# A change to a kernel

A Trainium2 kernel in raw Bass. Each change is traced through the code before it is run; then its result is given, and at the end why.

## The inputs

From the reference program:

~~~python
D_MODEL = 1024
BATCH = 1
SEQ = 1024
DEPTH = 1
DEC_BATCH = 8
DEC_SEQ = 4
PAST_LEN = 1024
PAGE_SIZE = 128
D_MIX = D_MODEL
MLA_HEADS = 8
QK_NOPE_DIM = 64
QK_ROPE_DIM = 32
QK_HEAD_DIM = QK_NOPE_DIM + QK_ROPE_DIM
V_HEAD_DIM = 64
Q_LORA_RANK = 256
KV_LORA_RANK = 128
MLA_WIDTH = MLA_HEADS * V_HEAD_DIM
RET_HEADS = 8
RET_DK = 64
RET_DV = 64
RET_WIDTH = RET_HEADS * RET_DV
RET_CHUNK = 128
ROPE_THETA = 10000.0
QUERY_BLOCK = 128
IN_SIZES = (Q_LORA_RANK, KV_LORA_RANK, QK_ROPE_DIM, RET_HEADS * RET_DK, RET_HEADS * RET_DK, RET_HEADS * RET_DV, RET_WIDTH)
D_IN = sum(IN_SIZES)
PEER_KEYS = 128
PEER_EXPERTS = PEER_KEYS * PEER_KEYS
PEER_HEADS = 8
PEER_QDIM = 256
PEER_TOPK = 16
PEER_BLOCK = 256
EPS = 1e-6
kernel_name = "hymba_mla_retnet_peer_step"
_drawn_inputs = setup_inputs
def setup_inputs(seed: int = 0) -> dict:
    key = jax.random.key(seed)
    ks = jax.random.split(key, 24)
    n_pages = PAST_LEN // PAGE_SIZE
    n_used = DEC_BATCH * n_pages
    n_pool = n_used + n_used // 4
    def nrm(k, shape, scale):
        return jax.random.normal(k, shape, jnp.float32) * scale
    def gain(k, shape):
        return 1.0 + 0.02 * jax.random.normal(k, shape, jnp.float32)
    page_table = jax.random.permutation(ks[0], n_pool)[:n_used].reshape(DEC_BATCH, n_pages).astype(jnp.int32)
    return {
        'x_prompt': nrm(ks[1], (BATCH, SEQ, D_MODEL), 1.0),
        'x_sample': nrm(ks[2], (DEC_BATCH, DEC_SEQ, D_MODEL), 1.0),
        'cache_kv_latent': nrm(ks[3], (DEPTH, n_pool, PAGE_SIZE, KV_LORA_RANK), 1.0),
        'cache_k_rope': nrm(ks[4], (DEPTH, n_pool, PAGE_SIZE, QK_ROPE_DIM), 1.0),
        'state_ret': nrm(ks[5], (DEPTH, DEC_BATCH, RET_HEADS, RET_DK, RET_DV), 0.5),
        'page_table': page_table,
        'attn_norm_w': gain(ks[6], (DEPTH, D_MODEL)),
        'w_in': nrm(ks[7], (DEPTH, D_MODEL, D_IN), D_MODEL ** -0.5),
        'q_a_norm_w': gain(ks[8], (DEPTH, Q_LORA_RANK)),
        'w_uq': nrm(ks[9], (DEPTH, Q_LORA_RANK, MLA_HEADS * QK_HEAD_DIM), Q_LORA_RANK ** -0.5),
        'q_norm_w': gain(ks[10], (DEPTH, QK_HEAD_DIM)),
        'kv_a_norm_w': gain(ks[11], (DEPTH, KV_LORA_RANK)),
        'w_ukv': nrm(ks[12], (DEPTH, KV_LORA_RANK, MLA_HEADS * (QK_NOPE_DIM + V_HEAD_DIM)), KV_LORA_RANK ** -0.5),
        'k_norm_w': gain(ks[13], (DEPTH, QK_HEAD_DIM)),
        'ret_norm_w': gain(ks[14], (DEPTH, RET_WIDTH)),
        'w_o': nrm(ks[15], (DEPTH, D_MIX, D_MODEL), D_MIX ** -0.5),
        'ffn_norm_w': gain(ks[16], (DEPTH, D_MODEL)),
        'w_peer_q': nrm(ks[17], (DEPTH, D_MODEL, PEER_HEADS * PEER_QDIM), D_MODEL ** -0.5),
        'peer_sub_keys1': nrm(ks[18], (DEPTH, PEER_KEYS, PEER_QDIM // 2), (PEER_QDIM // 2) ** -0.5),
        'peer_sub_keys2': nrm(ks[19], (DEPTH, PEER_KEYS, PEER_QDIM // 2), (PEER_QDIM // 2) ** -0.5),
        'peer_u': nrm(ks[20], (DEPTH, PEER_EXPERTS, D_MODEL), D_MODEL ** -0.5),
        'peer_v': nrm(ks[21], (DEPTH, PEER_EXPERTS, D_MODEL), 0.3),
    }
def setup_inputs(seed=0):
    import zlib
    import numpy as np
    out = dict(_drawn_inputs(seed))
    spreads = {}
    factors = {'q_a_norm_w': 8.0,
     'q_norm_w': 7.205,
     'k_norm_w': 8.0,
     'ret_norm_w': 3.692,
     'ffn_norm_w': 2.708}
    for name, (base, spread) in spreads.items():
        noise = np.random.default_rng([zlib.crc32(name.encode()), seed]).standard_normal(out[name].shape)
        drawn = base * np.exp(spread * noise) if base else spread * noise
        out[name] = __import__('jax').numpy.asarray(drawn.astype(out[name].dtype))
    for name, factor in factors.items():
        out[name] = (out[name] * factor).astype(out[name].dtype)
    return out
~~~

## The kernel

This version passes the check below. Parts that the changes do not touch are left out, as marked.

~~~python
from contextlib import ExitStack
import concourse.bass as bass
from concourse import mybir
ALU = mybir.AluOpType
ACT = mybir.ActivationFunctionType
F32 = mybir.dt.float32
I32 = mybir.dt.int32
U32 = mybir.dt.uint32
AX_X = mybir.AxisListType.X
P = 128
D = 1024
DC = D // P
TILES = 8
ST = 32
SEQS, STEPS = 8, 4
PAGES = 8
H = 8
NOPE, ROPE = 64, 32
QK = NOPE + ROPE
QR, KVR = 256, 128
LAT = QR + KVR + ROPE
K = 16
SLOTS = H * K
GROUPS, GS = 4, 32
# ... lines 25 to 30 left out
EPS = 1e-6
SCALE = QK ** -0.5
# ... lines 33 to 35 left out
        self.eng, self.sem, self.n, self.last = eng, sem, 0, None
    def done(self, instruction):
        instruction.then_inc(self.sem, 1)
        self.n += 1
        self.last = (self.sem, self.n)
    def raises(self, instruction, sem, value):
        instruction.then_inc(sem, 1)
        self.last = (sem, value)
    def wait(self, behind=0):
        if self.last is None:
            return
        sem, value = self.last
        if behind:
            assert sem is self.sem
            if value > behind:
                self.eng.wait_ge(sem, value - behind)
        else:
            self.eng.wait_ge(sem, value)
# ... lines 54 to 59 left out
def over(ap, axis, shape):
    return ap.unsqueeze(axis).to_broadcast(shape)
def hybrid_decoder_step(nc, x_prompt, x_sample, cache_latent, cache_rope, state, page_table,
# ... lines 63 to 69 left out
    with ExitStack() as ctx:
        def sb(name, shape, dt=F32):
            return ctx.enter_context(nc.sbuf_tensor(name, shape, dt))
        def sem(name):
            return ctx.enter_context(nc.semaphore(name))
        ps = ctx.enter_context(nc.psum_tensor("ps", [P, 8, 512], F32))
        acc = ps[:, 0:2, :]
        def bank(i, n=P, w=512):
            return ps[0:n, 2 + i, 0:w]
        ident = sb("ident", [P, P])
# ... lines 80 to 82 left out
        k_wb = sb("k_wb", [P, QK])
# ... lines 84 to 91 left out
        ptab = sb("ptab", [1, SEQS * PAGES], I32)
# ... lines 93 to 97 left out
        mix = sb("mix", [P, D])
        ss = sb("ss", [P, 4])
        lat = sb("lat", [P, LAT])
        latn = sb("latn", [P, QR + KVR])
        latT = sb("latT", [P, 3, P])
# ... lines 103 to 105 left out
        rq = sb("rq", [P, 512])
        rk = sb("rk", [P, 512])
        rv = sb("rv", [P, 512])
        rg = sb("rg", [P, 512])
        th = sb("th", [P, 512])
        R = sb("R", [P, 4, 64])
        root_x = sb("root_x", [P, 72])
        root_y = sb("root_y", [P, 72])
        root_t = sb("root_t", [P, 72])
# ... lines 115 to 117 left out
        sums = sb("sums", [P, H])
        xn = sb("xn", [P, 2, D])
# ... lines 120 to 129 left out
        arena = sb("arena", [P, 4352])
        junk = arena[:, 3072:4096]
        junk_lat = arena[:, 4096:4352]
        qbuf = arena[:, 0:768].rearrange("p (h d) -> p h d", h=H)
# ... lines 134 to 161 left out
        h_cur = sb("h_cur", [P, D])
# ... lines 163 to 166 left out
        coefs = sb("coefs", [P, SLOTS])
        dec_in = table[:, :].rearrange("p (h i) -> p h i", h=H)
        uq = wbuf[:, N_IN % 2].rearrange("p c n -> p (c n)")[:, 0:2 * 768].rearrange("p (c n) -> p c n", c=2)
# ... lines 170 to 200 stand in the diff
        same_s = table[:, 576:584]
# ... lines 202 to 207 stand in the diff
        w_in_buf = [sem("w_even_in"), sem("w_odd_in")]
# ... lines 209 to 252 left out
        gate_in = sem("gate_in")
# ... lines 254 to 258 left out
        dot_done = sem("dot_done")
# ... lines 260 to 262 left out
        acc_set = sem("acc_set")
# ... lines 264 to 268 left out
        y_stored = sem("y_stored")
# ... lines 270 to 273 left out
        s_cnew_in = sem("s_cnew_in")
# ... lines 275 to 278 left out
        s_ql_ready = sem("s_ql_ready")
        s_cross_ps = sem("s_cross_ps")
        s_cross_taken = sem("s_cross_taken")
        s_vexp = sem("s_vexp")
# ... lines 283 to 290 stand in the diff
        kn_ps = sem("kn_ps")
# ... lines 292 to 303 stand in the diff
        s_oT = sem("s_oT")
        N_CONST = 16
        PROJECT = [3, 3, 3, 3, 3, 5]
        QKV = [4, 4, 4, 3]
        ATTEND = [4] * H + [5, 5]
        OUT = [5, 5, 5, 3]
        PEER = [[2, 2], [2, 2], [2, 1], [2, 2], [2, 2], [1, 2], [2, 2], [1, 2], [2, 2]]
        TURN_OVER = 4
        def sites():
            bounds = []
            for t in range(TILES + 1):
                at = (t - 1) * SLOTS + sum(sum(two) for two in PEER[TURN_OVER:])
                if t < TILES:
# ... lines 317 to 323 stand in the diff
                    at += n
                    bounds.append(max(at, 0))
            assert at == SLOTS * TILES, at
# ... lines 327 to 342 left out
        def _(sp):
            for dst, src in ((ident, eye), (attn_wc, attn_w), (qa_wc, qa_w),
# ... lines 345 to 350 left out
                sp.dma_start(dst[:], src).then_inc(const_in, 16)
            def load_tile(t):
                if t:
                    sp.wait_ge(h_moved, t)
# ... lines 355 to 370 left out
            def load_mask(t):
                sp.wait_ge(inner_ready, t + 1)
                sp.dma_start(table[:, 0:(t + 1) * P], mask_rows[:, (TILES - 1 - t) * P:TILES * P]).then_inc(mask_in, 16)
            def front(t):
# ... lines 375 to 382 left out
                sp.wait_ge(scores_ready, H * (t + 1))
                sp.dma_start(table[:], ffn_w.partition_broadcast(P)).then_inc(ffn_in, 16)
# ... lines 385 to 389 left out
            def store_y(t):
                sp.wait_ge(y_ready, t + 1)
                if t < TILES:
                    y = y_prompt[t * P:(t + 1) * P, :].rearrange("(a q) d -> q a d", a=4)
                    sp.dma_start(y, ybuf[:]).then_inc(y_stored, 16)
                else:
                    y = y_sample.rearrange("(m c) d -> c m d", c=4)
                    for c in range(4):
                        sp.dma_start(y[c], ybuf[32 * c:32 * c + 8]).then_inc(y_stored, 16)
            load_tile(0)
            for t in range(TILES):
# ... lines 401 to 434 stand in the diff
            store_y(TILES - 1)
            store_y(TILES)
            sp.wait_ge(y_stored, 16 * (TILES + 4))
            sp.wait_ge(lat_stored, 32 * (TILES + 1))
            sp.wait_ge(s_R_stored, 16 * 32)
            sp.wait_ge(R_stored, 16)
        @block.gpsimd
        def _(pool):
            pool.iota(iota16[:], [[1, K]], channel_multiplier=0, allow_small_or_imprecise_dtypes=True).then_inc(const_set, 1)
            pool.memset(Z[:], 0.0).then_inc(const_set, 1)
            def u_rows(t, k):
# ... lines 446 to 448 left out
                if i >= U_RING:
                    pool.wait_ge(dot_done, i - U_RING + 1)
                of = 1 if t == TILES else t % 2
# ... lines 452 to 455 left out
            def v_rows(t, g, j):
# ... lines 457 to 459 left out
                at = g * GS + (j if t == TILES else (j % 4) * 8 + j // 4)
# ... lines 461 to 477 left out
        def _(pe):
# ... lines 479 to 668 left out
            def prompt_front(t, slots):
# ... lines 670 to 673 left out
                    slots()
# ... lines 675 to 730 stand in the diff
                queries(t, n)
                pe.wait_ge(rg_ready, t + 1)
                pe.wait_ge(s_q_ready, 1)
# ... lines 734 to 742 stand in the diff
                                   start=True, stop=True)
                mm.then_inc(s_ql_ps, 1)
                slots()
                pe.wait_ge(s_ql_ready, 1)
# ... lines 747 to 757 left out
                for h in range(H):
# ... lines 759 to 764 left out
                    pe.matmul(ps[a:a + 64, 7, :], kd[0:n, h * 64:(h + 1) * 64],
# ... lines 766 to 775 stand in the diff
                mm.then_inc(piece_done, 1)
# ... lines 777 to 801 left out
        def _(act):
            own = Steps(act, act_s)
            def gelu(t, g):
                act.wait_ge(dot_done, t * SLOTS + (g + 1) * GS)
                at = slice(g * GS, (g + 1) * GS)
# ... lines 807 to 964 left out
            def prompt_front(t, slots):
# ... lines 966 to 973 left out
                for s in range(H + 2):
# ... lines 975 to 997 stand in the diff
                own.raises(q_squares(t, n), squares, 4 * t + 3)
# ... lines 999 to 1007 stand in the diff
# ... lines 1008 to 1016 left out
            act.activation(xn[:, 1, 512:1024], bank(1), ACT.Copy).then_inc(xn_spread, 1)
# ... lines 1018 to 1023 left out
        def _(dve):
            own = Steps(dve, vec)
            def do(instruction_of, *args, behind=0, **kwargs):
                own.wait(behind)
                own.done(instruction_of(*args, **kwargs))
# ... lines 1029 to 1036 stand in the diff
                    do(dve.tensor_tensor, z, y, y, ALU.mult)
                    do(dve.scalar_tensor_tensor, out=z, in0=z, scalar=-0.5, in1=x, op0=ALU.mult, op1=ALU.mult)
                    do(dve.scalar_tensor_tensor, out=y, in0=z, scalar=1.5, in1=y, op0=ALU.add, op1=ALU.mult)
            def make_coefs(t, g):
                at = slice(g * GS, (g + 1) * GS)
# ... lines 1042 to 1046 left out
            def expert_slots(done, upto):
                for i in range(done, upto):
# ... lines 1049 to 1053 left out
                    dve.tensor_tensor_reduce(u, u, xn[:, 1 if t == TILES else t % 2], 1.0, 0.0, ALU.mult, ALU.add,
                                             dots[:, k:k + 1]).then_inc(dot_done, 1)
            def hand_numbers(t, g):
                if t >= 2 and g == 0:
                    dve.wait_ge(v_done, SLOTS * (t - 1))
                at = slice(g * GS, (g + 1) * GS)
                do_signal(handed, group_no(t, g) + 1, dve.transpose, codesT[:, t % 2, at], codes[:, t % 2, at])
            def hand_sample():
# ... lines 1062 to 1064 left out
                for j in range(4):
                    of = slice(32 * j, 32 * j + 32)
# ... lines 1067 to 1070 left out
            def turned_copy(t, j, n, scale):
                dve.wait_ge(turned, 3 * t + j + 1)
                src, dst = bank(0).rearrange("p (c q) -> p c q", c=4)[:, :, 0:n], xT[:, 0:4, 0:n]
# ... lines 1074 to 1082 left out
            def rotate(dst, src, cos, sin, tmp, shape, signal=None):
                half = shape[-1] // 2
                do(dve.tensor_tensor, tmp, src, cos, ALU.mult)
                do(dve.tensor_tensor, dst[:, :, 0:half], src[:, :, half:], sin[:, :, 0:half], ALU.mult, behind=1)
                do(dve.tensor_tensor, dst[:, :, half:], src[:, :, 0:half], sin[:, :, half:], ALU.mult, behind=2)
                if signal:
                    do_signal(*signal, dve.tensor_tensor, dst, dst, tmp, ALU.add)
                else:
                    do(dve.tensor_tensor, dst, dst, tmp, ALU.add)
            def heads(ap, d=64):
                return ap.rearrange("p (h d) -> p h d", d=d)
            def half(ap, a):
                return ap.rearrange("p (r a) d -> p a r d", a=2)[:, a]
# ... lines 1096 to 1310 left out
            def sample_queries():
# ... lines 1312 to 1314 left out
                do(dve.tensor_reduce, ms8[0:n, 0:8], heads(sqq[0:n], QK), AX_X, ALU.add)
                do(dve.tensor_scalar, root_x[0:n, 0:8], ms8[0:n, 0:8], 1.0 / QK, EPS, ALU.mult, ALU.add)
# ... lines 1317 to 1338 stand in the diff
                for g, b in ((0, 0), (1, 5)):
                    src = heads(bank(b, n), P)[:, :, 0:n]
                    dmat = half(dec_in_s[0:n].rearrange("p (h i) -> p h i", h=H), g)
                    own.wait()
# ... lines 1343 to 1365 left out
                do_signal(o_taken, t + 1, dve.tensor_tensor, oret[0:n], bank(1, n), crossv[0:n], ALU.add)
                group_mean(n)
# ... lines 1368 to 1415 stand in the diff
                sample_queries()
# ... lines 1417 to 1425 stand in the diff
# ... lines 1426 to 1441 left out
            dve.wait_ge(v_done, SLOTS * TILES - GS)
# ... lines 1443 to 1446 left out
def shape_constants():
    import numpy as np
    f = np.float32
    def rope(pos, width):
        half = width // 2
# ... lines 1452 to 1455 left out
    pos = np.concatenate([np.arange(TILES * P), TILES * P + np.tile(np.arange(STEPS), SEQS)])
    rope_rows = np.concatenate([rope(pos, ROPE), rope(pos, 64)], 1)
# ... lines 1458 to 1464 stand in the diff
        diff = i[None, :] - i[:, None]
        return np.where(diff[None] >= 0, np.exp(lg[:, None, None] * np.maximum(diff, 0)[None]), 0).astype(f)
# ... lines 1467 to 1471 left out
    same = (seq[:, None] == np.arange(SEQS)[None, :]).astype(f)
# ... lines 1473 to 1477 left out
    out = dict(
# ... lines 1479 to 1481 left out
        s_decay_in=s_in.reshape(ST, H * ST), s_decay_cross=np.exp(lg[None, :, None] * (s[:, None, None] + 1)) * same[:, None, :],
# ... lines 1483 to 1511 left out
        cache_latent=np.asarray(cache_kv_latent)[0], cache_rope=np.asarray(cache_k_rope)[0],
# ... lines 1513 to 1528 left out
        args.append(nc.dram_tensor(name, a.shape, mybir.dt.from_np(a.dtype), kind="ExternalInput").ap())
    for name, shape in outs.items():
        args.append(nc.dram_tensor(name, shape, F32, kind="ExternalOutput").ap())
# ... lines 1532 to 1537 left out
~~~

## The check

Each version is built for the chip and then run in the instruction-level simulator with its race detector on. The run must end, and the outputs must be finite and agree with the reference within bounds. A version can fail by a data race, a semaphore race, a deadlock, NaN or inf, wrong values, a read of memory that it has not written, or a refusal by the build. The simulator fills memory that was never written with NaN and refuses most reads of bytes that still belong to an earlier tile.

## Change 1, to the kernel above

~~~diff
--- before.py
+++ after.py
@@ -170,31 +170,38 @@
         ukv = wbuf[:, (N_IN + 1) % 2].rearrange("p c n -> p (c n)")
         uk, uv = ukv[:, 0:512], ukv[:, 512:1024]
         kflat = kT[:, :, :].rearrange("p h k -> p (h k)")
-        pg = kflat[:, 0:2560].rearrange("p (b j c) -> p b j c", b=2, j=PAGES)
-        cT = kflat[:, 2560:3584]
-        kpT = kflat[:, 3584:4608]
-        sqn = kflat[:, 4608:5632].rearrange("p (b c) -> p b c", b=2)
-        kp2 = kflat[:, 5632:6144].rearrange("p (j c) -> p j c", j=PAGES)
-        kpt = kflat[:, 6144:6400].rearrange("p (j c) -> p j c", j=PAGES)
-        sT = kflat[:, 6400:6688]
-        pT = kflat[:, 6688:6976]
-        prob = kflat[:, 6976:8004]
+        BATCH = 4
+        PG_RING = 6
+        pg = [kflat[:, KVR * PAGES * i:KVR * PAGES * (i + 1)] for i in range(PG_RING - 1)] + [xn[:, 0, :]]
+        cT = kflat[:, 5120:7168].rearrange("p (b c) -> p b c", b=2)
+        kpT = kflat[:, 7168:7680].rearrange("p (b c) -> p b c", b=2)
+        kp = kflat[:, 7680:7936]
+        kpt = kflat[:, 7936:8192]
+        qp4 = kflat[:, 5120:6144]
+        raw_rows = [arena[:, 1536:1792], arena[:, 1792:2048]] + [a[:, i * 256:(i + 1) * 256] for a in (rv, rg, th) for i in range(2)]
+        sqn = [rq, rk]
+        sT = arena[:, 0:1152].rearrange("p (j b c) -> p j b c", j=PAGES + 1, b=BATCH)
+        prob = arena[:, 1152:2180]
+        pT = arena[:, 2304:3456]
+        ss_k = arena[:, 3456:4032].rearrange("p (a b c) -> p a b c", a=2, b=BATCH)
+        root_s = (arena[:, 4032:4320], mix[:, 0:288], lat[:, 0:288])
         vflat = vN[:, :, :].rearrange("p t c -> p (t c)")
         Rs = vflat[:, 0:2048].rearrange("p (r b v) -> p r b v", r=4, b=SEQS)
         QT = vflat[:, 2048:2304].rearrange("p (b h s) -> p b h s", b=SEQS, h=H)
-        QPT = vflat[:, 2304:2560].rearrange("p (b h s) -> p b h s", b=SEQS, h=H)
+        QPT = h_cur[:, :].rearrange("p (q b h s) -> p q b h s", q=4, b=SEQS, h=H)
         OL = vflat[:, 2560:2816].rearrange("p (h b s) -> p h b s", h=H, b=SEQS)
         qnT = vflat[:, 2816:2944].rearrange("p (r t) -> p r t", r=4)
         kp2n = vflat[:, 2944:3008]
         kpTn = vflat[:, 3008:3040]
-        ss_k = vflat[:, 3040:3112]
+        ss_new = vflat[:, 3040:3104]
         rpages = vflat[:, 3112:3624].rearrange("p (j c) -> p j c", j=PAGES)
         ol = vflat[:, 3624:3752]
-        qp = vflat[:, 3752:4008]
+        kpw8 = vflat[:, 3752:4008]
         s4 = vflat[:, 4008:4012]
         mask4 = vflat[:, 4012:4016]
         ones32 = vflat[:, 4016:4024]
         smx = vflat[:, 4024:4032]
+        ss_raw = vflat[:, 4032:4048].rearrange("p (b j) -> p b j", b=2)
         dec_in_s = table[:, 640:896]
         wkT = table[:, 0:512].rearrange("p (r l) -> p r l", r=4)
         cross_s = table[:, 512:576].rearrange("p (h b) -> p h b", h=H)
@@ -202,6 +209,8 @@
         dec_state_s = table[:, 584:588]
         dec_k_s = table[:, 588:596]
         cnew = xT[0:STEPS]
+        def page(b, j):
+            return pg[b % PG_RING][:, j * KVR:(j + 1) * KVR]
         const_in = sem("const_in")
         const_set = sem("const_set")
         tile_in = sem("tile_in")
@@ -283,8 +292,10 @@
         s_R_ps = sem("s_R_ps")
         s_R_ready = sem("s_R_ready")
         s_R_stored = sem("s_R_stored")
-        pages_in = [sem("pages_even_in"), sem("pages_odd_in")]
-        kp2_ready = sem("kp2_ready")
+        latents_in = [sem(f"latents_in_{i}") for i in range(PG_RING)]
+        raw_in = [sem(f"raw_in_{i}") for i in range(SEQS // 2)]
+        s_free = sem("s_free")
+        kp_ready = sem("kp_ready")
         pageT_ps = sem("pageT_ps")
         cT_ready = sem("cT_ready")
         kpT_ready = sem("kpT_ready")
@@ -292,12 +303,14 @@
         kn_sq = sem("kn_sq")
         kn_taken = sem("kn_taken")
         sT_ps = sem("sT_ps")
+        sT_copied = sem("sT_copied")
         sT_ready = sem("sT_ready")
         s_ps = sem("s_ps")
         s_max = sem("s_max")
         s_prob = sem("s_prob")
         s_pT_ps = sem("s_pT_ps")
-        s_pT = sem("s_pT")
+        s_pT_a = sem("s_pT_a")
+        s_pT_b = sem("s_pT_b")
         s_o_ps = sem("s_o_ps")
         s_o = sem("s_o")
         s_oT_ps = sem("s_oT_ps")
@@ -317,7 +330,7 @@
                     sizes = PROJECT + QKV + ATTEND + OUT
                     before, after = sum(PEER[:TURN_OVER], []), sum(PEER[TURN_OVER:], [])
                 else:
-                    sizes = PROJECT + [8, 8] + [7] * SEQS + OUT + [0] * len(sum(PEER, []))
+                    sizes = PROJECT + [8, 8] + [4] * SEQS + [4] * 6 + OUT + [0] * len(sum(PEER, []))
                     before, after = [SLOTS * TILES - at - sum(sizes)], []
                     assert before[0] >= 0
                 for n in sizes + before + after:
@@ -401,34 +414,44 @@
                 front(t)
             for dst, src in ((cross_s[0:ST], s_decay_cross), (same_s[0:ST], s_same),
                              (dec_state_s, s_decay_state), (dec_k_s[0:ST], s_decay_k),
-                             (dec_in_s[0:ST], s_decay_in), (rpages, rope_pages), (mask4[0:ST], mask_new)):
+                             (dec_in_s[0:ST], s_decay_in), (rpages, rope_pages), (mask4, mask_new)):
                 sp.dma_start(dst, src).then_inc(s_const_in, 16)
             for r in range(4):
                 for b in range(SEQS):
                     sp.dma_start(Rs[:, r, b, :], state[b, 2 * r:2 * r + 2].rearrange("h k v -> (h k) v")).then_inc(s_state_in, 16)
-            def load_pages(b):
-                if b >= 2:
-                    sp.wait_ge(s_o, b - 1)
+            def page_no(b, j):
+                return sp.value_load(ptab[0:1, b * PAGES + j:b * PAGES + j + 1], min_val=0, max_val=cache_latent.shape[0] - 1)
+            def load_latents(b):
                 for j in range(PAGES):
-                    page = sp.value_load(ptab[0:1, b * PAGES + j:b * PAGES + j + 1], min_val=0,
-                                         max_val=cache_latent.shape[0] - 1)
-                    sp.dma_start(pg[:, b % 2, j, 0:KVR], cache_latent[bass.ds(page, 1)].rearrange("o p c -> (o p) c")).then_inc(pages_in[b % 2], 16)
-                    sp.dma_start(pg[:, b % 2, j, KVR:], cache_rope[bass.ds(page, 1)].rearrange("o p c -> (o p) c")).then_inc(pages_in[b % 2], 16)
-            load_pages(0)
-            load_pages(1)
+                    sp.dma_start(page(b, j), cache_latent[bass.ds(page_no(b, j), 1)].rearrange("o p c -> (o p) c")).then_inc(latents_in[b % PG_RING], 16)
+            def load_raw(b):
+                for j in range(PAGES):
+                    sp.dma_start(raw_rows[b][:, j * ROPE:(j + 1) * ROPE],
+                                 cache_rope[bass.ds(page_no(b, j), 1)].rearrange("o p c -> (o p) c")).then_inc(raw_in[b // 2], 16)
+            for b in range(PG_RING - 1):
+                load_latents(b)
             for w in range(O_0):
                 load_piece(TILES, w)
             store_y(TILES - 2)
+            sp.wait_ge(gate_in, TILES)
+            for b in range(2):
+                load_raw(b)
+            sp.wait_ge(dot_done, SLOTS * (TILES - 1))
+            load_latents(PG_RING - 1)
             store_latents(TILES, lat_sample, pe_sample, ST)
             for b in range(SEQS):
                 sp.dma_start(cnew[:, b, :], latn[b * STEPS:(b + 1) * STEPS, QR:QR + KVR]).then_inc(s_cnew_in, 16)
+            sp.wait_ge(s_free, 1)
             for b in range(2, SEQS):
-                load_pages(b)
+                load_raw(b)
             sp.wait_ge(s_R_ready, 4)
             for b in range(SEQS):
                 for r in range(4):
                     sp.dma_start(R_sample[b, 2 * r:2 * r + 2].rearrange("h k v -> (h k) v"), Rs[:, r, b, :]).then_inc(s_R_stored, 16)
             sp.dma_start(R_prompt.rearrange("(r h) k v -> (h k) r v", h=2), R[:]).then_inc(R_stored, 16)
+            sp.wait_ge(s_o, 1)
+            for b in range(PG_RING, SEQS):
+                load_latents(b)
             sp.dma_start(table[:], ffn_w.partition_broadcast(P)).then_inc(ffn_in, 16)
             for w in range(O_0, PIECES):
                 load_piece(TILES, w)
@@ -675,56 +698,78 @@
                 out(t, P, slots)
                 for s in range(H + 1):
                     peer(t, s, P, slots)
-            def sample_sequence(b):
-                pe.wait_ge(pages_in[b % 2], 16 * 2 * PAGES * (b // 2 + 1))
-                pe.wait_ge(kp2_ready, b + 1)
+            def pages_turn(b):
+                pe.wait_ge(latents_in[b % PG_RING], 16 * PAGES * (b // PG_RING + 1))
+                pe.wait_ge(kp_ready, b + 1)
                 if b:
-                    pe.wait_ge(s_oT, b)
+                    pe.wait_ge(cT_ready, b)
+                    pe.wait_ge(kpT_ready, b)
                 for j in range(PAGES):
-                    pe.transpose(ps[:, 2 + j // 4, (j % 4) * P:(j % 4 + 1) * P], pg[:, b % 2, j, 0:KVR], ident[:])
-                for j in range(PAGES):
-                    mm = pe.transpose(ps[0:64, 4 + j // 4, (j % 4) * P:(j % 4 + 1) * P], kp2[:, j, :], ident[:])
+                    pe.transpose(ps[:, 2 + j // 4, (j % 4) * P:(j % 4 + 1) * P], page(b, j), ident[:])
+                for q in range(2):
+                    mm = pe.transpose(ps[:, 4, q * P:(q + 1) * P], kp[:, q * P:(q + 1) * P], ident[:])
                 mm.then_inc(pageT_ps, 1)
+            def key_norms(b):
                 pe.wait_ge(cT_ready, b + 1)
-                pe.wait_ge(kpT_ready, b + 1)
                 for j in range(PAGES + 1):
                     m = (PAGES + 1) * b + j
                     if m >= 2:
                         pe.wait_ge(kn_sq, m - 1)
-                    lhs = cT[:, j * P:(j + 1) * P] if j < PAGES else latT[:, 2, b * STEPS:(b + 1) * STEPS]
+                    lhs = cT[:, b % 2, j * P:(j + 1) * P] if j < PAGES else latT[:, 2, b * STEPS:(b + 1) * STEPS]
                     n = P if j < PAGES else STEPS
                     pe.matmul(ps[0:n, 6 + m % 2, :], lhs, uk, start=True, stop=True).then_inc(kn_ps, 1)
+            def page_scores(b):
+                pe.wait_ge(kpT_ready, b + 1)
+                if b:
+                    pe.wait_ge(sT_copied, b)
+                q = QT[:, b].rearrange("p h s -> p (h s)")
                 for j in range(PAGES + 1):
                     n = P if j < PAGES else STEPS
-                    c = cT[:, j * P:(j + 1) * P] if j < PAGES else latT[:, 2, b * STEPS:(b + 1) * STEPS]
-                    k = kpT[:, j * P:(j + 1) * P] if j < PAGES else kpTn[:, b * STEPS:(b + 1) * STEPS]
-                    q = QT[:, b].rearrange("p h s -> p (h s)")
-                    qr = QPT[:, b].rearrange("p h s -> p (h s)")
-                    pe.matmul(ps[0:n, 2, j * 32:(j + 1) * 32], c, q, start=True, stop=False)
-                    pe.matmul(ps[0:n, 2, j * 32:(j + 1) * 32], k[0:32], qr[0:32], start=False, stop=True)
+                    c = cT[:, b % 2, j * P:(j + 1) * P] if j < PAGES else latT[:, 2, b * STEPS:(b + 1) * STEPS]
+                    k = kpT[:, b % 2, (j // 4) * P:(j // 4 + 1) * P] if j < PAGES else kpTn[0:32, b * STEPS:(b + 1) * STEPS]
+                    qr = QPT[:, j % 4, b] if j < PAGES else QPT[0:32, 0, b]
+                    pe.matmul(ps[0:n, 5, j * 32:(j + 1) * 32], c, q, start=True, stop=False)
+                    mm = pe.matmul(ps[0:n, 5, j * 32:(j + 1) * 32], k, qr.rearrange("p h s -> p (h s)"), start=False, stop=True)
+                mm.then_inc(sT_ps, 1)
+            def batch_softmax(i, slots):
+                pe.wait_ge(sT_ready, i + 1)
+                pe.wait_ge(kn_sq, (PAGES + 1) * (5 if i == 0 else SEQS))
+                for j in range(PAGES):
+                    pe.transpose(ps[:, 6 + j // 4, (j % 4) * P:(j % 4 + 1) * P], sT[:, j].rearrange("p b c -> p (b c)"), ident[:])
+                pe.transpose(ps[:, 5, 304:304 + STEPS], sT[0:STEPS, PAGES].rearrange("p b c -> p (b c)"),
+                             ident[0:STEPS, 0:STEPS]).then_inc(s_ps, 1)
+                slots()
+                pe.wait_ge(s_prob, i + 1)
+                for j in range(PAGES):
+                    pe.transpose(ps[:, 6 + j // 4, (j % 4) * P:(j % 4 + 1) * P], prob[:, j * P:(j + 1) * P], ident[:])
+                pe.transpose(ps[0:STEPS, 5, 0:P], prob[:, 1024:1028], ident[:]).then_inc(s_pT_ps, 1)
+                slots()
+                pe.wait_ge(s_pT_a, i + 1)
+                pe.wait_ge(s_pT_b, i + 1)
+                if i == 0:
+                    pe.wait_ge(s_cnew_in, 16 * SEQS)
                 for j in range(PAGES + 1):
                     n = P if j < PAGES else STEPS
-                    k = kpT[:, j * P:(j + 1) * P] if j < PAGES else kpTn[:, b * STEPS:(b + 1) * STEPS]
-                    mm = pe.matmul(ps[0:n, 3, j * 8:(j + 1) * 8], k[32:64], ones32[32:64], start=True, stop=True)
-                mm.then_inc(sT_ps, 1)
-                pe.wait_ge(sT_ready, b + 1)
-                for j in range(PAGES):
-                    pe.transpose(ps[0:32, 4 + j // 4, (j % 4) * P:(j % 4 + 1) * P], sT[:, j * 32:(j + 1) * 32], ident[:])
-                pe.wait_ge(kn_sq, (PAGES + 1) * (b + 1))
-                pe.transpose(ps[0:32, 6, 0:STEPS], sT[0:STEPS, 256:288], ident[0:STEPS, 0:STEPS]).then_inc(s_ps, 1)
-                pe.wait_ge(s_prob, b + 1)
-                for j in range(PAGES):
-                    pe.transpose(ps[:, 2, j * 32:(j + 1) * 32], prob[0:32, j * P:(j + 1) * P], ident[0:32, 0:32])
-                pe.transpose(ps[0:STEPS, 2, 256:288], prob[0:32, 1024:1028], ident[0:32, 0:32]).then_inc(s_pT_ps, 1)
-                pe.wait_ge(s_pT, b + 1)
-                if b == 0:
-                    pe.wait_ge(s_cnew_in, 16 * SEQS)
-                for j in range(PAGES):
-                    pe.matmul(ps[0:32, 3, 0:KVR], pT[:, j * 32:(j + 1) * 32], pg[:, b % 2, j, 0:KVR],
-                              start=(j == 0), stop=False)
-                pe.matmul(ps[0:32, 3, 0:KVR], pT[0:STEPS, 256:288], cnew[:, b, :], start=False, stop=True).then_inc(s_o_ps, 1)
-                pe.wait_ge(s_o, b + 1)
-                pe.transpose(ps[:, 4, 0:32], ol[0:32, :], ident[0:32, 0:32]).then_inc(s_oT_ps, 1)
+                    for c in range(BATCH):
+                        b = BATCH * i + c
+                        mm = pe.matmul(ps[32 * c:32 * c + 32, 5, P:2 * P], pT[0:n, j * P + 32 * c:j * P + 32 * c + 32],
+                                       page(b, j) if j < PAGES else cnew[:, b, :], start=(j == 0), stop=(j == PAGES))
+                mm.then_inc(s_o_ps, 1)
+                slots()
+                pe.wait_ge(s_o, i + 1)
+                pe.transpose(ps[:, 5, 2 * P:3 * P], ol[:, :], ident[:]).then_inc(s_oT_ps, 1)
+            def sample_sequences(slots):
+                pages_turn(0)
+                for b in range(SEQS):
+                    if b + 1 < SEQS:
+                        pages_turn(b + 1)
+                    key_norms(b)
+                    slots()
+                    if b == BATCH:
+                        batch_softmax(0, slots)
+                        pe.wait_ge(s_oT, 1)
+                    page_scores(b)
+                batch_softmax(1, slots)
             def sample_front(slots):
                 t, n = TILES, ST
                 project_all(t, n, slots)
@@ -734,9 +779,11 @@
                 for r in range(4):
                     pe.transpose(ps[:, 2, r * 32:(r + 1) * 32], mix[0:n, r * P:(r + 1) * P], ident[0:n, 0:n])
                 for h in range(H):
-                    pe.transpose(ps[0:32, 3, h * 32:(h + 1) * 32], qp[0:n, h * 32:(h + 1) * 32], ident[0:n, 0:n])
+                    pe.transpose(ps[:, 3, h * 32:(h + 1) * 32], qp4[0:n, h * P:(h + 1) * P], ident[0:n, 0:n])
                 pe.transpose(ps[0:64, 4, 0:32], kp2n[0:n, :], ident[0:n, 0:n]).then_inc(s_q_ps, 1)
                 pe.wait_ge(s_q_copied, 1)
+                for b in range(SEQS):
+                    pe.matmul(ps[0:STEPS, 4, 256 + b * H:256 + (b + 1) * H], kpTn[32:64, b * STEPS:(b + 1) * STEPS], ones32[32:64], start=True, stop=True)
                 for h in range(H):
                     a = 64 * (h % 2)
                     mm = pe.matmul(ps[:, 4 + h % 2, (h // 2) * 32:(h // 2 + 1) * 32], wkT[a:a + 64, h // 2, :], qnT[a:a + 64, h // 2, :],
@@ -766,10 +813,8 @@
                               mix[0:n, (h % 2) * 512:(h % 2 + 1) * 512], start=True, stop=True).then_inc(s_R_ps, 1)
                 pe.wait_ge(o_taken, t + 1)
                 slots()
-                for b in range(SEQS):
-                    sample_sequence(b)
-                    slots()
-                pe.wait_ge(s_oT, SEQS)
+                sample_sequences(slots)
+                pe.wait_ge(s_oT, 2)
                 for h in range(H):
                     mm = pe.matmul(ps[0:n, 2, h * 64:(h + 1) * 64], OL[:, h].rearrange("p b s -> p (b s)"),
                                    uv[:, h * 64:(h + 1) * 64], start=True, stop=True)
@@ -975,23 +1020,53 @@
                     attention(t, s)
                     slots()
                 out_and_peer(t, P, slots, P if t + 1 < TILES else ST)
-            def sample_sequence(b):
+            def pages_turned(b):
                 act.wait_ge(pageT_ps, b + 1)
+                if b >= 2:
+                    act.wait_ge(sT_ps, b - 1)
                 own.wait()
-                own.done(act.activation(cT[:, 0:512], bank(0), ACT.Copy))
-                own.raises(act.activation(cT[:, 512:1024], bank(1), ACT.Copy), cT_ready, b + 1)
+                own.done(act.activation(cT[:, b % 2, 0:512], bank(0), ACT.Copy))
+                own.raises(act.activation(cT[:, b % 2, 512:1024], bank(1), ACT.Copy), cT_ready, b + 1)
+                own.raises(act.activation(kpT[:, b % 2, :], bank(2, P, 256), ACT.Copy), kpT_ready, b + 1)
+            def key_squares(b):
                 for j in range(PAGES + 1):
                     m = (PAGES + 1) * b + j
                     n = P if j < PAGES else STEPS
                     act.wait_ge(kn_ps, m + 1)
                     if m >= 2:
                         act.wait_ge(kn_taken, m - 1)
-                    own.raises(act.activation(sqn[0:n, m % 2, :], ps[0:n, 6 + m % 2, :], ACT.Square), kn_sq, m + 1)
-                act.wait_ge(s_max, b + 1)
-                own.done(act.activation(prob[0:32, 0:1024], ps[0:32, 4:6, :].rearrange("p a b -> p (a b)"), ACT.Exp,
-                                        bias=smx[0:32, 3:4], scale=SCALE, accum_out=smx[0:32, 4:5]))
-                own.raises(act.activation(prob[0:32, 1024:1028], s4[0:32], ACT.Exp, bias=smx[0:32, 3:4], scale=SCALE,
-                                          accum_out=smx[0:32, 5:6]), s_prob, b + 1)
+                    own.raises(act.activation(sqn[m % 2][0:n, :], ps[0:n, 6 + m % 2, :], ACT.Square), kn_sq, m + 1)
+            def scores_copied(b):
+                act.wait_ge(sT_ps, b + 1)
+                c = b % BATCH
+                own.wait()
+                own.done(act.activation(sT[:, 0:PAGES, c, :], ps[:, 5, 0:256].rearrange("p (j c) -> p j c", j=PAGES), ACT.Copy))
+                own.raises(act.activation(sT[0:STEPS, PAGES, c, :], ps[0:STEPS, 5, 256:288], ACT.Copy), sT_copied, b + 1)
+            def batch_softmax(i, slots):
+                slots()
+                act.wait_ge(s_max, i + 1)
+                own.wait()
+                own.done(act.activation(prob[:, 0:1024], ps[:, 6:8, :].rearrange("p a b -> p (a b)"), ACT.Exp,
+                                        bias=smx[:, 3:4], scale=SCALE, accum_out=smx[:, 4:5]))
+                own.raises(act.activation(prob[:, 1024:1028], s4, ACT.Exp, bias=smx[:, 3:4], scale=SCALE,
+                                          accum_out=smx[:, 5:6]), s_prob, i + 1)
+                slots()
+                act.wait_ge(s_pT_ps, i + 1)
+                if i == 0:
+                    act.wait_ge(y_stored, 16 * (TILES - 1))
+                own.raises(act.activation(pT[:, 0:512], ps[:, 6, :], ACT.Copy), s_pT_a, i + 1)
+                slots()
+            def sample_sequences(slots):
+                pages_turned(0)
+                for b in range(SEQS):
+                    if b + 1 < SEQS:
+                        pages_turned(b + 1)
+                    key_squares(b)
+                    if b == BATCH:
+                        batch_softmax(0, slots)
+                    slots()
+                    scores_copied(b)
+                batch_softmax(1, slots)
             def sample_front(slots):
                 t, n = TILES, ST
                 project(t, n, slots)
@@ -999,9 +1074,7 @@
                 slots()
                 retention(t, n, (3, 4))
                 slots()
-                for b in range(SEQS):
-                    sample_sequence(b)
-                    slots()
+                sample_sequences(slots)
                 out_and_peer(t, n, slots, 0)
                 gate_exps(t, n)
                 slots()
@@ -1029,8 +1102,8 @@
             def do_signal(sem_, value, instruction_of, *args, behind=0, **kwargs):
                 own.wait(behind)
                 own.raises(instruction_of(*args, **kwargs), sem_, value)
-            def root(n, w):
-                x, y, z = (a[0:n, 0:w] for a in (root_x, root_y, root_t))
+            def root(n, w, at=(root_x, root_y, root_t)):
+                x, y, z = (a[0:n, 0:w] for a in at)
                 do(dve.tensor_scalar, y.bitcast(I32), x.bitcast(I32), 1, None, ALU.logical_shift_right)
                 do(dve.tensor_scalar, y.bitcast(I32), y.bitcast(I32), -1.0, float(0x5f3759df), ALU.mult, ALU.add)
                 for _ in range(3):
@@ -1317,22 +1390,26 @@
                 root(n, 8)
                 norm_queries(n, True)
                 do(dve.tensor_tensor, heads(mix[0:n, 0:512]), qbuf[0:n, :, 0:NOPE], over(k_wb[0:n, 0:NOPE], 1, [n, H, NOPE]), ALU.mult)
-                do(dve.tensor_copy, heads(qp[0:n], ROPE), qbuf[0:n, :, NOPE:])
+                do(dve.tensor_copy, qp4[0:n].rearrange("p (h q c) -> p h q c", h=H, q=4), over(qbuf[0:n, :, NOPE:], 2, [n, H, 4, ROPE]))
                 rotated_key(kp2n[0:n, 0:32], n)
                 do_signal(s_q_ready, 1, dve.tensor_tensor, kp2n[0:n, 32:64], lat[0:n, QR + KVR:], lat[0:n, QR + KVR:], ALU.mult)
                 dve.wait_ge(s_q_ps, 1)
                 do(dve.tensor_copy, qnT[:].rearrange("p r t -> p (r t)"), bank(0, P, 128))
-                for b in range(SEQS):
-                    do(dve.tensor_copy, QPT[0:32, b], bank(1, 32, 256).rearrange("p (h b s) -> p h b s", h=H, b=SEQS)[:, :, b, :])
+                dve.wait_ge(acc_set, TILES)
+                do(dve.memset, QPT, 0.0)
+                for q in range(4):
+                    of = slice(32 * q, 32 * q + 32)
+                    do(dve.tensor_copy, QPT[of, q], ps[of, 3, 0:256].rearrange("p (h b s) -> p b h s", h=H, b=SEQS), behind=min(q, 1))
                 do_signal(s_q_copied, 1, dve.tensor_copy, kpTn[0:64], bank(2, 64, 32))
                 dve.wait_ge(s_ql_ps, 1)
-                for b in range(SEQS):
-                    for a in range(2):
-                        src = bank(2 + a, P, 128).rearrange("p (h b s) -> p h b s", h=4, b=SEQS)[:, :, b, :]
-                        if (b, a) != (SEQS - 1, 1):
-                            do(dve.tensor_copy, half(QT[:, b], a), src)
-                        else:
-                            do_signal(s_ql_ready, 1, dve.tensor_copy, half(QT[:, b], a), src)
+                do(dve.tensor_copy, ss_new[0:STEPS], ps[0:STEPS, 4, 256:320])
+                for a in range(2):
+                    src = bank(2 + a, P, 128).rearrange("p (r b s) -> p b r s", r=4, b=SEQS)
+                    dst = QT.rearrange("p b (r a) s -> p a b r s", a=2)[:, a]
+                    if a == 0:
+                        do(dve.tensor_copy, dst, src)
+                    else:
+                        do_signal(s_ql_ready, 1, dve.tensor_copy, dst, src)
             def sample_retention():
                 t, n = TILES, ST
                 dve.wait_ge(inner_ps, t + 1)
@@ -1368,48 +1445,76 @@
                 group_spread(n)
                 group_root(n)
                 group_gate(n)
-            def sample_sequence(b):
-                dve.wait_ge(pages_in[b % 2], 16 * 2 * PAGES * (b // 2 + 1))
-                raw = pg[:, b % 2, :, KVR:]
-                do(dve.tensor_tensor, kp2[:, :, 32:64], raw, over(k_wb[:, NOPE:], 1, [P, PAGES, ROPE]), ALU.mult)
-                rotate(kp2[:, :, 0:32], kp2[:, :, 32:64], rpages[:, :, 0:32], rpages[:, :, 32:64], kpt, [P, PAGES, ROPE])
-                do_signal(kp2_ready, b + 1, dve.tensor_tensor, kp2[:, :, 32:64], raw, raw, ALU.mult)
-                dve.wait_ge(pageT_ps, b + 1)
-                do(dve.tensor_copy, kpT[0:64, 0:512], bank(2, 64))
-                do_signal(kpT_ready, b + 1, dve.tensor_copy, kpT[0:64, 512:1024], bank(3, 64))
+                do_signal(s_free, 1, dve.memset, ss_k[:], 1.0)
+            def pages_keys(b):
+                if b % 2 == 0:
+                    dve.wait_ge(raw_in[b // 2], 16 * 2 * PAGES)
+                if b:
+                    dve.wait_ge(pageT_ps, b)
+                raw, k3, tmp = (heads(a, ROPE) for a in (raw_rows[b], kp, kpt))
+                do(dve.tensor_tensor, heads(kpw8, ROPE), raw, over(k_wb[:, NOPE:], 1, [P, PAGES, ROPE]), ALU.mult)
+                rotate(k3, heads(kpw8, ROPE), rpages[:, :, 0:32], rpages[:, :, 32:64], tmp, [P, PAGES, ROPE], (kp_ready, b + 1))
+                do(dve.tensor_tensor, tmp, raw, raw, ALU.mult)
+                do(dve.tensor_reduce, ss_raw[:, b % 2], tmp, AX_X, ALU.add)
+            def key_sums(b):
+                i, c = divmod(b, BATCH)
                 for j in range(PAGES + 1):
                     m = (PAGES + 1) * b + j
                     n = P if j < PAGES else STEPS
                     dve.wait_ge(kn_sq, m + 1)
-                    do_signal(kn_taken, m + 1, dve.tensor_reduce, ss_k[0:n, j * 8:(j + 1) * 8], heads(sqn[0:n, m % 2, :]), AX_X, ALU.add)
-                dve.wait_ge(sT_ps, b + 1)
-                do(dve.tensor_tensor, ss_k[:, 0:64], ss_k[:, 0:64], bank(1, P, 64), ALU.add)
-                do(dve.tensor_tensor, ss_k[0:STEPS, 64:72], ss_k[0:STEPS, 64:72], ps[0:STEPS, 3, 64:72], ALU.add)
-                do(dve.tensor_scalar, root_x[:, 0:72], ss_k, 1.0 / QK, EPS, ALU.mult, ALU.add)
-                root(P, 72)
-                do(dve.tensor_tensor, heads(sT[:, 0:256], STEPS), heads(bank(0, P, 256), STEPS),
-                   over(root_y[:, 0:64], 2, [P, 64, STEPS]), ALU.mult)
-                do_signal(sT_ready, b + 1, dve.tensor_tensor, heads(sT[0:STEPS, 256:288], STEPS), heads(ps[0:STEPS, 2, 256:288], STEPS),
-                          over(root_y[0:STEPS, 64:72], 2, [STEPS, H, STEPS]), ALU.mult)
-                dve.wait_ge(s_ps, b + 1)
-                do(dve.tensor_reduce, smx[0:32, 0:1], ps[0:32, 4:6, :].rearrange("p a b -> p (a b)"), AX_X, ALU.max)
-                do(dve.tensor_tensor, s4[0:32], bank(4, 32, STEPS), mask4[0:32], ALU.add)
-                do(dve.tensor_reduce, smx[0:32, 1:2], s4[0:32], AX_X, ALU.max)
-                do(dve.tensor_tensor, smx[0:32, 2:3], smx[0:32, 0:1], smx[0:32, 1:2], ALU.max)
-                do_signal(s_max, b + 1, dve.tensor_scalar, smx[0:32, 3:4], smx[0:32, 2:3], -SCALE, None, ALU.mult)
-                dve.wait_ge(s_pT_ps, b + 1)
-                do(dve.tensor_copy, pT[:, 0:256], bank(0, P, 256))
-                do_signal(s_pT, b + 1, dve.tensor_copy, pT[0:STEPS, 256:288], ps[0:STEPS, 2, 256:288])
-                dve.wait_ge(s_prob, b + 1)
-                do(dve.tensor_tensor, smx[0:32, 6:7], smx[0:32, 4:5], smx[0:32, 5:6], ALU.add)
-                do(dve.reciprocal, smx[0:32, 6:7], smx[0:32, 6:7])
-                dve.wait_ge(s_o_ps, b + 1)
-                do_signal(s_o, b + 1, dve.tensor_scalar, ol[0:32], bank(1, 32, KVR), smx[0:32, 6:7], None, ALU.mult)
-                dve.wait_ge(s_oT_ps, b + 1)
-                do_signal(s_oT, b + 1, dve.tensor_copy, OL[:, :, b, :], heads(bank(2, P, 32), STEPS))
+                    do_signal(kn_taken, m + 1, dve.tensor_reduce, ss_k[0:n, i, c, j * 8:(j + 1) * 8], heads(sqn[m % 2][0:n, :]), AX_X, ALU.add)
+                pages = ss_k[:, i, c, 0:64].rearrange("p (j h) -> p j h", j=PAGES)
+                do(dve.tensor_tensor, pages, pages, over(ss_raw[:, b % 2], 2, [P, PAGES, H]), ALU.add)
+            def scores_scaled(i):
+                new = ss_k[0:STEPS, i, :, 64:72]
+                do(dve.tensor_tensor, new, new, ss_new[0:STEPS, 32 * i:32 * i + 32].rearrange("p (b h) -> p b h", b=BATCH), ALU.add)
+                do(dve.tensor_scalar, root_s[0][:], ss_k[:, i].rearrange("p b c -> p (b c)"), 1.0 / QK, EPS, ALU.mult, ALU.add)
+                root(P, 288, root_s)
+                ry = root_s[1].rearrange("p (b c) -> p b c", b=BATCH)
+                dve.wait_ge(sT_copied, BATCH * (i + 1))
+                for c in range(BATCH):
+                    of = sT[:, 0:PAGES, c, :].rearrange("p j (h s) -> p j h s", h=H)
+                    do(dve.tensor_tensor, of, of, over(ry[:, c, 0:64].rearrange("p (j h) -> p j h", j=PAGES), 3, [P, PAGES, H, STEPS]), ALU.mult, behind=min(c, 1))
+                of = sT[0:STEPS, PAGES].rearrange("p b (h s) -> p b h s", h=H)
+                do_signal(sT_ready, i + 1, dve.tensor_tensor, of, of, over(ry[0:STEPS, :, 64:72], 3, [STEPS, BATCH, H, STEPS]), ALU.mult)
+            def batch_softmax(i, slots):
+                slots()
+                dve.wait_ge(s_ps, i + 1)
+                do(dve.tensor_reduce, smx[:, 0:1], ps[:, 6:8, :].rearrange("p a b -> p (a b)"), AX_X, ALU.max)
+                do(dve.tensor_tensor, s4, ps[:, 5, 304:304 + STEPS], mask4, ALU.add)
+                do(dve.tensor_reduce, smx[:, 1:2], s4, AX_X, ALU.max)
+                do(dve.tensor_tensor, smx[:, 2:3], smx[:, 0:1], smx[:, 1:2], ALU.max)
+                do_signal(s_max, i + 1, dve.tensor_scalar, smx[:, 3:4], smx[:, 2:3], -SCALE, None, ALU.mult)
+                slots()
+                dve.wait_ge(s_pT_ps, i + 1)
+                if i == 0:
+                    dve.wait_ge(y_stored, 16 * (TILES - 1))
+                do(dve.tensor_copy, pT[:, 512:1024], ps[:, 7, :])
+                do_signal(s_pT_b, i + 1, dve.tensor_copy, pT[0:STEPS, 1024:1152], ps[0:STEPS, 5, 0:P])
+                dve.wait_ge(s_prob, i + 1)
+                do(dve.tensor_tensor, smx[:, 6:7], smx[:, 4:5], smx[:, 5:6], ALU.add)
+                do(dve.reciprocal, smx[:, 6:7], smx[:, 6:7])
+                slots()
+                dve.wait_ge(s_o_ps, i + 1)
+                do_signal(s_o, i + 1, dve.tensor_scalar, ol, ps[:, 5, P:2 * P], smx[:, 6:7], None, ALU.mult)
+                dve.wait_ge(s_oT_ps, i + 1)
+                do_signal(s_oT, i + 1, dve.tensor_copy, OL[:, :, BATCH * i:BATCH * (i + 1), :],
+                          ps[:, 5, 2 * P:3 * P].rearrange("p (b h s) -> p h b s", b=BATCH, h=H))
+            def sample_sequences(slots):
+                pages_keys(0)
+                for b in range(SEQS):
+                    if b + 1 < SEQS:
+                        pages_keys(b + 1)
+                    if b == BATCH:
+                        scores_scaled(0)
+                    key_sums(b)
+                    if b == BATCH:
+                        batch_softmax(0, slots)
+                    slots()
+                scores_scaled(1)
+                batch_softmax(1, slots)
             def sample_front(slots):
                 t, n = TILES, ST
-                do(dve.memset, ss_k[:], 1.0)
                 do_signal(s_set, 1, dve.memset, ones32[:], 1.0)
                 project(t, n, slots)
                 dve.wait_ge(s_const_in, 16 * 7)
@@ -1417,9 +1522,7 @@
                 slots()
                 sample_retention()
                 slots()
-                for b in range(SEQS):
-                    sample_sequence(b)
-                    slots()
+                sample_sequences(slots)
                 dve.wait_ge(piece_done, PIECES * t + O_0)
                 do_signal(wide_ready, 3 * t + 2, dve.tensor_copy, mix[0:n, 0:512], bank(0, n))
                 out_and_peer(t, n, slots, 0)
@@ -1458,7 +1561,7 @@
     rope_pages = rope(np.arange(PAGES * P), ROPE).reshape(PAGES, P, 64).transpose(1, 0, 2)
     q, c = np.arange(P)[:, None], np.arange((2 * TILES - 1) * P)[None, :]
     mask_rows = np.where(c - (TILES - 1) * P <= q, 0.0, -1e30).astype(f)
-    mask_new = np.where(np.arange(STEPS)[None, :] <= (np.arange(ST) % STEPS)[:, None], 0.0, -1e30).astype(f)
+    mask_new = np.where(np.arange(STEPS)[None, :] <= (np.arange(P) % STEPS)[:, None], 0.0, -1e30).astype(f)
     lg = np.log1p(-np.power(f(2.0), f(-5.0) - np.arange(H, dtype=f))).astype(f)
     def inner(c):
         i = np.arange(c, dtype=f)
~~~

### Trace

1. The diff, in order.
- Views: `pg` becomes six 1024-column slots, five in `kflat` 0:5120 and one in `xn[:, 0, :]`. `cT` 5120:7168, `kpT` 7168:7680, `kp` 7680:7936 and `kpt` 7936:8192 follow; `qp4` overlays 5120:6144.
- `sT`, `prob`, `pT`, `ss_k` and part of `root_s` move to `arena`. `raw_rows` sit in arena, rv, rg, th; `sqn` is rq and rk; `QPT` is `h_cur`.
- Semaphores: `latents_in` x6, `raw_in` x4, `s_free`, `kp_ready`, `sT_copied`, `s_pT_a`, `s_pT_b`.
- Slot sizes: `[7]*8` becomes `[4]*8 + [4]*6`.
- SP: loads are split and delayed by `gate_in`, `dot_done`, `s_free`, `s_o`; `mask4` takes 128 rows.
- PE, ACT, DVE: pages are turned one sequence ahead, scores go to PSUM bank 5, softmax runs per four sequences. The new keys' rope sums go to bank 4 columns 256:320.

2. Sizes. 5*1024 = 5120, and the last view ends at 8192; the old code reached 8004 and `kT` spans heads by keys, 8*1024. `QPT` is 4*8*8*4 = 1024, the width of `h_cur`. In arena: `sT` 9*4*32 = 1152, `prob` 1152:2180, `pT` 2304:3456, `ss_k` 2*4*72 = 576 to 4032, root to 4320 of 4352. `ss_raw` ends at 4048. `raw_rows[0:2]` (1536:2048) meets `prob`. ACT writes `prob` after `s_max` 1, which DVE raises after `pages_keys(1)`, so that pair is ordered.

3. Slot counts: 16+56 = 72 before, 16+32+24 = 72 now. Calls: eight in the b loop and three per `batch_softmax` on PE, on ACT and on DVE, 14 each. Equal.

4. DMA counts. `raw_in[0]` collects two loads of 8*16 = 256, and DVE waits `16 * 2 * PAGES` = 256. `latents_in[0]` reaches 128 for b=0. The load of b=6 is issued after `s_o` 1, which follows PE's wait for 128; then PE waits 256. Slots 0 and 1 are last read by batch 0's output matmuls, before `s_o_ps` 1. Every wait is for a full count.

5. First writes. Latents 0 to 4 go in after `front(7)`, whose `scores_ready` 64 means all of `kT` has been read. Latents 5 wait `dot_done` 896, the end of tile 6, the last dot user of `xn[:, 0]`; tiles 7 and 8 use half 1. The sample starts at 7*128+18 = 914 dots, so SP cannot stall there. Raw rows 2 to 7 wait `s_free`, raised after `group_gate`. Raw rows 0 and 1 rest on `gate_in` 8, whose increment is left out.

6. Is `h_cur` free? `dve.wait_ge(acc_set, TILES)` precedes the memset. Where `load_tile` puts the sample's x is left out, so nothing printed shows x in `h_cur`. The memset fills all 128 rows and then four quadrants are copied. q=0 waits fully and the others use behind=1, which covers the memset.

7. PE turning. `pages_turn(b)` waits `cT_ready` b and `kpT_ready` b, so banks 2, 3 and 4 were copied. b=0 waits `kp_ready` 1, raised by DVE after retention. `cT[:, b % 2]` is rewritten when `sT_ps` >= b-1, meaning `page_scores(b-2)` is over; b=2 waits 1, b=7 waits 6. `kp` is rewritten after `pageT_ps` b.

8. Banks 6 and 7. m >= 2 waits `kn_sq` m-1. Batch 0 waits 45 = 9*5, batch 1 waits 72. At m=45 and 46, after batch 0, the last readers are the `pT` copies, and PE waited for `s_pT_a` and `s_pT_b`. In `sqn`, rq and rk are first written after `kn_ps` 1, which lies behind `kp_ready`.

9. Bank 5. `page_scores(b)` waits `sT_copied` b. Columns 304:308 are written after `sT_ready`, itself after `sT_copied` 4 or 8. `prob`'s last transpose writes 0:128 after `s_prob`, behind DVE's read of 304:308. Output matmuls write 128:256 in four quadrants; each starts its own group, and a start clears bits only in its own quadrant. PE waits `s_oT` 1 before `page_scores(4)`.

10. Bank 4: eight products with K on rows 32:64, then `wkT` products at rows 0:64 into bank 4 and rows 64:128 into bank 5. The Trainium skill warns of different row tiles of one tiling mode in one bank. Here bank 4 takes a 32-row operand, then a 64-row one covering the same rows; the row-64 products go to bank 5. The later starts clear bits, not the data at 256:320.

11. Values. `kp` transposes put page j at rows 32*(j%4), block j//4; `QPT[:, j % 4, b]` is zero elsewhere, so a 128-row product gives the 32-row dot. `ss_raw` adds raw squares over 32, as ones32 did. Batch rows are 32c+4h+s; `mask_new` uses row % 4, and `OL` reads (b h s). `ss_k`'s unwritten rows in columns 64:72 hold 1.0. Correct.

12. Deadlock over interleaving at b=4? PE: norms(4), slots #4, `s_ps`, #5, `s_pT_ps`, #6, `s_o_ps`, #7, `s_oT_ps`. DVE: `scores_scaled(0)`, sums(4), #4, `s_max`, #5, copy, #6, `s_o`, wait `s_oT_ps`, #7. So PE runs #7 before DVE's #7. Ends of calls: 914+20+16 = 950, then #7 covers 978 to 981. Group edges are at 960 (#2) and 992 (#10), so no edge lies in #7. The final wait on `SLOTS * TILES - GS` suggests v work trails by a group. The exact place of `make_coefs` is left out.

13. Other cycles: `scores_scaled(0)` needs `sT_copied` 4, given by ACT in b=3, and PE's `pages_turn(5)` needs `kp_ready` 6, raised just before it. `pages_turn(6)` needs latents 6, after `s_o` 1. `y_stored` 112 comes from `store_y(6)`, issued early on SP. These close.

14. Operands. The new `tensor_tensor` forms have at most three free dims. `memset(QPT)` has four free dims, but they are contiguous; whether the builder merges them is not shown. Output partitions at 96 are legal start tiles. A DVE op takes at most one PSUM input throughout. `ol` and `pT` copies write fp32 SBUF.

15. `root_s` scratch: `mix[:, 0:288]` is written after the state products were consumed, and attention output overwrites it later. `lat[:, 0:288]` misses the rope columns 384:416. What `store_latents` reads is left out; the cnew loads use `latn`.

16. Weighing: no printed line shows a fault. The riskiest accesses are `QPT` over `h_cur`, closed by `acc_set` TILES, and DVE's wait on `s_oT_ps` one slot call behind PE, closed by the absence of a group edge in 978 to 981. The forecast is a pass, with residual risk in unseen `h_cur`, arena and slot lines and in the wide memset.

Verdict before the run: it passes the check (chance of passing: 73 in 100).

### Result

The version passed the check. It also gave the right result on a Trainium2 chip.

## Why change 1 passed

A near version failed with a data race:

~~~text
PsumBankConflict: PSUM bank conflict (core 0): PE WRITE(ps) and the earlier PE WRITE(ps) both use PSUM bank 5, partitions 0-31, and nothing orders them: the earlier instruction is PE instruction #5483 and engine PE is only synchronized with PE instructions through #5471. PSUM collision: two Tensor Engine matmuls from different row tiles (stationary operands at SBUF partitions 0 and 32, tiling mode 32x128) write the same PSUM bank quadrant (partitions 0-127 and 0-127) without ordering. The PE array runs different row tiles of one tiling mode concurrently; on trn2 this is NRT error 1004 (PSUM_COLLISION) at 4 or more fp32 columns per matmul and silently wrong sums at 1-2 columns.
[cut]
~~~

From that version to this one:

~~~diff
--- before.py
+++ after.py
@@ -189,5 +189,5 @@
         Rs = vflat[:, 0:2048].rearrange("p (r b v) -> p r b v", r=4, b=SEQS)
         QT = vflat[:, 2048:2304].rearrange("p (b h s) -> p b h s", b=SEQS, h=H)
-        QPT = vflat[:, 2304:2560].rearrange("p (b h s) -> p b h s", b=SEQS, h=H)
+        QPT = h_cur[:, :].rearrange("p (q b h s) -> p q b h s", q=4, b=SEQS, h=H)
         OL = vflat[:, 2560:2816].rearrange("p (h b s) -> p h b s", h=H, b=SEQS)
         qnT = vflat[:, 2816:2944].rearrange("p (r t) -> p r t", r=4)
@@ -726,9 +726,9 @@
                 for j in range(PAGES + 1):
                     n = P if j < PAGES else STEPS
-                    a = 32 * (j % 4)
                     c = cT[:, b % 2, j * P:(j + 1) * P] if j < PAGES else latT[:, 2, b * STEPS:(b + 1) * STEPS]
-                    k = kpT[a:a + 32, b % 2, (j // 4) * P:(j // 4 + 1) * P] if j < PAGES else kpTn[0:32, b * STEPS:(b + 1) * STEPS]
+                    k = kpT[:, b % 2, (j // 4) * P:(j // 4 + 1) * P] if j < PAGES else kpTn[0:32, b * STEPS:(b + 1) * STEPS]
+                    qr = QPT[:, j % 4, b] if j < PAGES else QPT[0:32, 0, b]
                     pe.matmul(ps[0:n, 5, j * 32:(j + 1) * 32], c, q, start=True, stop=False)
-                    mm = pe.matmul(ps[0:n, 5, j * 32:(j + 1) * 32], k, QPT[a:a + 32, b].rearrange("p h s -> p (h s)"), start=False, stop=True)
+                    mm = pe.matmul(ps[0:n, 5, j * 32:(j + 1) * 32], k, qr.rearrange("p h s -> p (h s)"), start=False, stop=True)
                 mm.then_inc(sT_ps, 1)
             def batch_softmax(i, slots):
@@ -1396,5 +1396,9 @@
                 dve.wait_ge(s_q_ps, 1)
                 do(dve.tensor_copy, qnT[:].rearrange("p r t -> p (r t)"), bank(0, P, 128))
-                do(dve.tensor_copy, QPT, bank(1, P, 256).rearrange("p (h b s) -> p b h s", h=H, b=SEQS))
+                dve.wait_ge(acc_set, TILES)
+                do(dve.memset, QPT, 0.0)
+                for q in range(4):
+                    of = slice(32 * q, 32 * q + 32)
+                    do(dve.tensor_copy, QPT[of, q], ps[of, 3, 0:256].rearrange("p (h b s) -> p b h s", h=H, b=SEQS), behind=min(q, 1))
                 do_signal(s_q_copied, 1, dve.tensor_copy, kpTn[0:64], bank(2, 64, 32))
                 dve.wait_ge(s_ql_ps, 1)
~~~

Rope scores are where this could most easily have broken. `kp` is transposed in 128-column blocks, so page j's rotated keys land at rows 32*(j%4) of `kpT`.

The near version multiplied those rows alone, `kpT[a:a + 32, ...]` with `a = 32 * (j % 4)`. Consecutive pages thus used stationary operands at 0, 32, 64 and 96, all writing bank 5. The message reports exactly that: starts 0 and 32, mode 32x128, bank 5. It names no source line; the pair is likely the rope products of pages 0 and 1. Their output columns are disjoint, which does not help, and nothing ordered them.

This version takes all 128 rows, `k = kpT[:, b % 2, ...]`, against `QPT[:, j % 4, b]`. That copy holds the queries in quadrant j%4 and zeros elsewhere, from `do(dve.memset, QPT, 0.0)` and four quadrant copies. The other pages' keys add zero, so the sum is the 32-row dot. The only 32-row operand left there is `kpTn[0:32]`, at row 0.

The deciding rule is on the skill page on PSUM and in the message: row tiles of one tiling mode must not write one bank quadrant concurrently. Both give error 1004 at 4 or more fp32 columns; these products write 32. The near version on a chip: not run.

The trace in hindsight. Step 11 came closest: "a 128-row product gives the 32-row dot". It used that only for values. Step 9, on bank 5, checked columns, copies and start bits but not row tiles; step 10 applied the row-tile warning to the `kpTn` and `wkT` products, not to `page_scores`. Step 16 ranked `QPT` over `h_cur` first, a different risk.



Steps 5, 6, 12 and 15 rested on left-out lines: the `gate_in` increment, where x is loaded, the place of `make_coefs`, and what `store_latents` reads. Step 14 left the four-dimension memset open. The simulator pass settles that the build accepts it and that the interleaving at b=4 ends. The chip run gave the right result too.

To carry over. When keys are packed in 32-row quadrants, check the start partition of each matmul's stationary operand as well as its output columns. 32-row operands at different starts in one tiling mode, writing one PSUM bank quadrant unordered, collide; a full 128-row operand against zero-padded queries avoids it.
